# A change to a kernel

A Trainium2 kernel in raw Bass for eight cores. Each change is traced through the code before it is run; then its result is given, and at the end why.

## The inputs

From the reference program:

~~~python
D_MODEL = 1024
BATCH = 8
SEQ = 4096
DEPTH = 2
N_MIXERS = 2
D_FF = 2816
CONV_WIDTH = 31
ATTN_GROUPS = ((128, 1), (512, 4), (2048, 16))
N_GROUPS = len(ATTN_GROUPS)
HEADS_PER_GROUP = 8
HEAD_DIM = 128
QKV_COLS = N_GROUPS * 3 * HEADS_PER_GROUP * HEAD_DIM
ATTN_OUT = HEADS_PER_GROUP * HEAD_DIM
ATTN_BLOCK = 128
NORM_EPS = 1e-6
N_CONV_LAYERS = (DEPTH + N_MIXERS - 1) // N_MIXERS
N_ATTN_LAYERS = DEPTH // N_MIXERS
kernel_name = "hybrid_conformer_conv_dilated_attn_macaron"
def setup_inputs(seed: int = 0) -> dict:
    key = jax.random.key(seed)
    ks = jax.random.split(key, 16)
    nrm = lambda k, shape, scale: jax.random.normal(k, shape, jnp.float32) * scale
    return {
        "x": nrm(ks[0], (BATCH, SEQ, D_MODEL), 1.0),
        "norm_g": 1.0 + nrm(ks[1], (DEPTH, 3, D_MODEL), 0.02),
        "ffn_w_in": nrm(ks[2], (DEPTH, 2, D_MODEL, 2 * D_FF), D_MODEL ** -0.5),
        "ffn_w_out": nrm(ks[3], (DEPTH, 2, D_FF, D_MODEL), D_FF ** -0.5),
        "conv_w_pw1": nrm(ks[4], (N_CONV_LAYERS, D_MODEL, 2 * D_MODEL), D_MODEL ** -0.5),
        "conv_b_pw1": nrm(ks[5], (N_CONV_LAYERS, 2 * D_MODEL), 0.01),
        "conv_w_dw": nrm(ks[6], (N_CONV_LAYERS, CONV_WIDTH, D_MODEL), CONV_WIDTH ** -0.5),
        "conv_b_dw": nrm(ks[7], (N_CONV_LAYERS, D_MODEL), 0.01),
        "conv_norm_g": 1.0 + nrm(ks[8], (N_CONV_LAYERS, D_MODEL), 0.02),
        "conv_w_pw2": nrm(ks[9], (N_CONV_LAYERS, D_MODEL, D_MODEL), D_MODEL ** -0.5),
        "conv_b_pw2": nrm(ks[10], (N_CONV_LAYERS, D_MODEL), 0.01),
        "attn_w_qkv": nrm(ks[11], (N_ATTN_LAYERS, D_MODEL, QKV_COLS), D_MODEL ** -0.5),
        "attn_q_norm": 1.0 + nrm(ks[12], (N_ATTN_LAYERS, N_GROUPS, HEAD_DIM), 0.02),
        "attn_k_norm": 1.0 + nrm(ks[13], (N_ATTN_LAYERS, N_GROUPS, HEAD_DIM), 0.02),
        "attn_w_o": nrm(ks[14], (N_ATTN_LAYERS, ATTN_OUT, D_MODEL), ATTN_OUT ** -0.5),
    }
~~~

## The kernel

This version passes the check below. Parts that the changes do not touch are left out, as marked.

~~~python
import collections
import contextlib
import numpy as np
import concourse.bass as bass
import concourse.mybir as mybir
from concourse.bass_utils import run_bass_kernel_spmd
F32 = mybir.dt.float32
BF16 = mybir.dt.bfloat16
AF = mybir.ActivationFunctionType
ALU = mybir.AluOpType
P = 128
D = 1024
DC = 8
FF = 2816
FC = 22
T = 512
NHEAD = 8
DIL = (1, 4, 16)
EPS = 1e-6
CW = 31
NEG = -30000.0
# ... lines 22 to 28 stand in the diff
STQ = "act"
class Res:
    __slots__ = ("w", "r")
# ... lines 32 to 34 left out
def mkres(n):
    return [Res() for _ in range(n)]
# ... lines 37 to 40 left out
class Prog:
    ENG = ("pe", "act", "dve", "pool", "sp")
    def __init__(self, nc):
        self.nc = nc
        self.sem = {e: nc.alloc_semaphore(name="cs_" + e) for e in self.ENG if e != "sp"}
# ... lines 46 to 54 left out
    def op(self, eng, fn, reads=(), writes=(), inc=True, chan=None, chain=False):
# ... lines 56 to 75 left out
        for k, (s, v) in evs.items():
            if eng != "sp" and s is self.sem[eng]:
# ... lines 78 to 82 left out
            waits.append((s, v))
# ... lines 84 to 95 left out
        self.q[eng].append((waits, fn, incs))
# ... lines 97 to 105 left out
    def barrier(self):
        evs = []
        for e in self.ENG:
            if e != "sp" and self.cnt[e] > 0:
                evs.append((self.sem[e], self.cnt[e]))
        for c in self.chans:
            if c.n > 0:
                evs.append((c.sem, c.n * 16))
        for e in self.ENG:
            waits = []
            for s, v in evs:
                if e != "sp" and s is self.sem[e]:
# ... lines 118 to 121 left out
                waits.append((s, v))
            self.q[e].append((waits, None, None))
# ... lines 124 to 143 left out
class Bank:
    def __init__(self, t):
        self.t = t
        self.res = Res()
class WStream:
    def __init__(self, K, kind, slots, plan):
        self.K = K
        self.kind = kind
        self.slots = slots
        self.sres = mkres(len(slots))
# ... lines 154 to 164 left out
    def acquire(self):
        k = self.pos
        self.pos += 1
        assert k < self.released + len(self.slots)
        self.K.wforce(self, k)
        n = len(self.slots)
        return self.slots[k % n], self.sres[k % n]
    def release(self):
        self.released += 1
# ... lines 174 to 178 left out
    def issue(self):
        K = self.K
        pg = K.pg
# ... lines 182 to 184 left out
        idx = self.plan[k]
        slot, sres, ch = self.slots[s], self.sres[s], self.chs[s]
        conv = K.convA if self.kind == "A" else K.convB
        scr = K.wA if self.kind == "A" else K.wB
        scr_res = K.wA_res if self.kind == "A" else K.wB_res
        nel = 2048 if self.kind == "A" else K.srcB(idx)[1] * 128
        if idx in conv:
# ... lines 192 to 202 left out
        st = K.load_part(self.kind, idx, k0, k1)
        def finish(age0=len(K.loads)):
            K.cast_part(slot[:, k0 * w:k1 * w], st, (k1 - k0) * w, sres)
            if last:
# ... lines 207 to 213 stand in the diff
            conv.add(idx)
            self.part = 0
            self.filled += 1
        else:
            self.part += 1
class Kern:
# ... lines 220 to 226 stand in the diff
        self.stage_i = 0
        self.conv_i = 0
        self.cst_i = 0
        self.loads = collections.deque()
        self.bg = collections.deque()
        self.bg2 = collections.deque()
# ... lines 233 to 239 stand in the diff
        self.build()
    def srcA(self, idx):
        if idx < 88:
# ... lines 243 to 247 left out
        if idx < 120:
            g, hh = divmod(idx - 96, 8)
            return self.d_qkv, g * 3072 + hh * 128, g * 3072 + 1024 + hh * 128
        g, pr = divmod(idx - 120, 4)
# ... lines 252 to 266 left out
    def load_part(self, kind, idx, k0, k1):
        pg = self.pg
        s = self.stage_i % NST
        self.stage_i += 1
        st, stres, ch = self.stageF[s], self.stage_res[s], self.stage_ch[s]
        if kind == "A":
            src, ca, cb = self.srcA(idx)
            sv = src.rearrange("(a p) c -> p a c", p=P)
# ... lines 275 to 282 left out
        else:
            src, kc, c0 = self.srcB(idx)
            sv = src.rearrange("(a p) c -> p a c", p=P)
            stv = st[:, 0:(k1 - k0) * 128].rearrange("p (a c) -> p a c", c=128)
            pg.op("sp", lambda e: e.dma_start(out=stv, in_=sv[:, k0:k1, c0:c0 + 128]), writes=[stres], chan=ch)
        return s
# ... lines 289 to 300 stand in the diff
            return act
        if oth.wants():
            return oth
        return act if act.wants() else None
    def blocked(self, ws):
# ... lines 306 to 312 stand in the diff
        while True:
            ws = self.pick()
            if ws is None or self.blocked(ws):
# ... lines 316 to 318 left out
        while k not in ws.done:
# ... lines 320 to 325 left out
    def preconv(self):
# ... lines 327 to 333 left out
        for kind, idx in items:
            conv = self.convA if kind == "A" else self.convB
            scr = self.wA[idx] if kind == "A" else self.wB[idx]
            sres = self.wA_res[idx] if kind == "A" else self.wB_res[idx]
# ... lines 338 to 340 left out
            for k0 in range(0, kc, pn):
# ... lines 342 to 353 left out
                st, stres = self.stageF[s], self.stage_res[s]
# ... lines 355 to 373 left out
    def tick(self, n=1):
        self.wpump()
        self.pump(n)
        self.pump2()
    def drain(self, tag=None):
# ... lines 379 to 387 stand in the diff
        nc, pg, S, NT = self.nc, self.pg, self.S, self.NT
        op = pg.op
# ... lines 390 to 403 left out
        self.d_out = nc.dram_tensor("out", [S, D], F32, kind="ExternalOutput").ap()
        wA = nc.dram_tensor("wA", [NA, P, 2048], BF16).ap()
        wB = nc.dram_tensor("wB", [NB, P, FF], BF16).ap()
# ... lines 407 to 412 left out
        self.qk_s = nc.dram_tensor("qk_s", [3, 2, NHEAD, P, S], BF16).ap()
        self.v_s = nc.dram_tensor("v_s", [3, S, D], BF16).ap()
# ... lines 415 to 417 left out
        self.dgs_res = mkres(16)
        up_d = nc.dram_tensor("up_d", [2, DC, P, 512], BF16).ap()
        hs_d = nc.dram_tensor("hs_d", [2, DC, P, 512], BF16).ap()
        self.up_d = [[up_d[s][c] for c in range(DC)] for s in range(2)]
        self.hs_d = [[hs_d[s][c] for c in range(DC)] for s in range(2)]
        self.up_res = [mkres(DC) for _ in range(2)]
        self.hs_res = [mkres(DC) for _ in range(2)]
        self.att_res = Res()
# ... lines 426 to 433 stand in the diff
            self.vcol = sb("vcol", [P, DC, NVR], F32)
            self.g32 = sb("g32", [P, DC, 6], F32)
            self.cbias = sb("cbias", [P, 32], F32)
            self.cgain = sb("cgain", [P, 32], F32)
            self.qkcol = sb("qkcol", [P, 6], F32)
            self.epsc = sb("epsc", [P, 2], F32)
# ... lines 440 to 442 left out
            with contextlib.ExitStack() as es:
# ... lines 444 to 472 left out
                op("dve", lambda e: e.tensor_scalar(out=self.g32[:, :, 0:6], in0=self.vcol[:, :, 0:6], scalar1=float(np.sqrt(D)),
                                                    scalar2=None, op0=ALU.mult), reads=[self.c_res], writes=[self.c_res])
                pg.barrier()
# ... lines 476 to 497 stand in the diff
                        self.bg2.append(self.preconv())
                    self.ffn_pair(0, 1)
# ... lines 500 to 503 left out
                self.drain()
                while self.bg2:
                    self.pump2()
                self.flush_stores(0)
                pg.barrier()
# ... lines 509 to 520 stand in the diff
                self.ch_xin = [pg.chan(f"xin3_{i}") for i in range(3)]
                self.aot = [self.sbp(f"aot{i}", [P, NHEAD, T], BF16) for i in range(2)]
                self.aot_res = mkres(2)
                self.ch_ao = [pg.chan(f"aoin{i}") for i in range(2)]
                planA, planB = [], []
# ... lines 526 to 538 left out
                for i in range(NT):
# ... lines 540 to 544 left out
                    self.bg.append((("out", i), self.store_out(i % 3, i)))
                self.drain()
# ... lines 547 to 553 stand in the diff
        self.xT = [sbp(f"xT{i}", [P, DC, T], F32) for i in range(ns)]
        self.xT_res = [mkres(DC) for _ in range(ns)]
        self.sq = [sbp(f"sq{i}", [P, T], F32) for i in range(2)]
        self.sq_res = mkres(2)
        self.sq_i = 0
        self.acc = [sbp(f"acc{i}", [P, T], F32) for i in range(2)]
        self.acc_res = mkres(2)
        self.accb = [sbp(f"accb{i}", [P, T], BF16) for i in range(2)]
# ... lines 562 to 569 stand in the diff
        self.Gflat = [sbp(f"G{i}", [P, FC * T], BF16) for i in range(ng)]
        self.G = [g[:, :].rearrange("p (j t) -> p j t", t=T) for g in self.Gflat]
        self.cvf = [g[:, 0:16 * T].bitcast(F32).rearrange("p (c t) -> p c t", t=T) for g in self.Gflat]
        self.G_res = [mkres(FC) for _ in range(ng)]
        self.sg = [sbp(f"sg{i}", [P, T], F32) for i in range(2)]
        self.sg_res = mkres(2)
        self.sg_i = 0
    def alloc_phase1(self):
        sbp, pg = self.sbp, self.pg
# ... lines 579 to 581 left out
        NU = 32 * UW
        flat = sbp("cbuf", [P, 2 * NU + 4 * 2304], BF16)
        self.up = [flat[:, s * NU:(s + 1) * NU].rearrange("p (g m) -> p g m", m=UW) for s in range(2)]
        self.up_res_sb = [mkres(DC) for _ in range(2)]
        self.ctabw = flat[:, NU:NU + 2304].bitcast(F32)
        self.cpat = flat[:, NU + 2304:NU + 2368].bitcast(F32)
        self.ctab_res = Res()
        self.dg = [flat[:, 2 * NU + k * 2304:2 * NU + (k + 1) * 2304] for k in range(4)]
        self.dg_res = mkres(4)
# ... lines 591 to 605 stand in the diff
        self.vst_ch = [pg.chan(f"vst{i}") for i in range(4)]
        self.vst_i = 0
        self.ust = [sbp(f"ust{i}", [P, T], BF16) for i in range(4)]
        self.ust_res = mkres(4)
        self.ust_ch = [pg.chan(f"ust{i}") for i in range(4)]
        self.ust_i = 0
        self.up_ch = [[pg.chan(f"up{s}_{i}") for i in range(2)] for s in range(2)]
        self.hp_ch = [[pg.chan(f"hp{s}_{i}") for i in range(2)] for s in range(2)]
        self.hr_ch = [[pg.chan(f"hr{s}_{i}") for i in range(2)] for s in range(2)]
        self.halo = sbp("halo", [P, 32, 8], BF16)
        self.halo_res = Res()
# ... lines 617 to 620 left out
    def build_dg(self):
        op = self.pg.op
        op("sp", lambda e: e.dma_start(out=self.ctabw, in_=self.d_ctab[:, 0:1152]), writes=[self.ctab_res], chan=self.ch_ctab)
        op("sp", lambda e: e.dma_start(out=self.cpat, in_=self.d_ctab[:, 1216:1248]), writes=[self.ctab_res], chan=self.ch_ctab)
# ... lines 625 to 633 stand in the diff
            op(STQ, lambda e, k=k, c=c: e.dma_start(out=self.dg_s[c], in_=self.dg[k]),
               reads=[self.dg_res[k]], writes=[self.dgs_res[c]], chan=self.dg_ch[k])
            yield
    def load_dg(self):
        k = self.dg_i % 4
# ... lines 639 to 645 stand in the diff
        gres = self.G_res[s]
        op("sp", lambda e: e.dma_start(out=xtm, in_=self.d_x[i * T:(i + 1) * T, :].rearrange("(p b) d -> p b d", b=4)),
# ... lines 648 to 650 left out
        for dc in range(DC):
            b = self.bank()
            for tb in range(4):
                op("pe", lambda e, b=b, dc=dc, tb=tb: e.transpose(out=b.t[:, tb * 128:(tb + 1) * 128],
                                                                  in_=xtm[:, tb, dc * 128:(dc + 1) * 128],
                                                                  identity=self.ident_f[:, :]),
                   reads=gres, writes=[b.res], inc=(tb == 3))
            op("dve", lambda e, b=b, dc=dc: e.tensor_copy(out=self.xT[s][:, dc, :], in_=b.t[:, :]),
               reads=[b.res], writes=[self.xT_res[s][dc]])
# ... lines 660 to 668 stand in the diff
                   reads=self.xT_res[s], writes=[self.xs_res[i]], chan=self.ch_xs[s])
    def store_out(self, s, i):
        op = self.pg.op
        for tb in range(4):
# ... lines 673 to 687 left out
            dst = self.d_out[i * T:(i + 1) * T, :].rearrange("(p b) d -> b p d", b=4)[tb]
# ... lines 689 to 696 left out
    def stat_chunk(self, a, src, src_res, dc):
# ... lines 698 to 705 left out
        dst, dres = (self.accb[a], self.accb_res[a]) if dc == DC - 1 else (acc, self.acc_res[a])
        op("pool", lambda e: e.tensor_tensor(out=dst[:, :], in0=acc[:, :], in1=sq[:, :], op=ALU.add),
           reads=[self.acc_res[a], self.sq_res[k]], writes=[dres])
    def stat_close(self, a, lead=1, poly=False):
# ... lines 710 to 716 stand in the diff
                op("pe", lambda e, q=q: e.matmul(b.t[:, 0:128], self.blk_b[:, :], self.accb[a][:, q * 128:(q + 1) * 128],
                                                 start=(q == 0), stop=(q == 3)),
                   reads=[self.accb_res[a], self.c_res], writes=[b.res], inc=(q == 3))
# ... lines 720 to 725 left out
        dst, dres = self.rstd[k], self.rstd_res[k]
        op("act", lambda e: e.activation(out=dst[:, 0:n], in_=b.t[:, 0:n], func=AF.Ln, bias=self.epsc[:, 0:1]),
           reads=[b.res, self.c_res], writes=[dres])
# ... lines 729 to 743 stand in the diff
        for dc in range(DC):
            op("pe", lambda e, dc=dc: e.matmul(b.t[:, :], sv[:, dc, half * 128:(half + 1) * 128], h[:, dc, :],
                                               start=(dc == 0), stop=(dc == DC - 1)),
               reads=[sres, h_res[dc]], writes=[b.res], inc=(dc == DC - 1))
    def order(self, n, lead):
        seq = [(0, k) for k in range(lead)]
        for k in range(n):
            seq.append((1, k))
            if k + lead < n:
                seq.append((0, k + lead))
        return seq
    def ffn_in(self, gs, h, h_res, slot, sres, j):
        op = self.pg.op
        sv = slot[:, :].rearrange("p (a c) -> p a c", c=256)
        bg, bu = self.bank(), self.bank()
# ... lines 759 to 766 left out
    def ffn_out(self, gs, s, slot, sres, dc):
        op = self.pg.op
        xT, xres = self.xT[s], self.xT_res[s]
        sv = slot[:, :].rearrange("p (a c) -> p a c", c=128)
# ... lines 771 to 777 left out
    def ffn_pair(self, li, gnext):
        held = {}
        self.active = "A"
        for s, j in self.order(FC, 3):
            if j == 0:
                self.drain(("norm", s))
# ... lines 784 to 789 left out
        self.active = "B"
        st = [None, None]
        for s, dc in self.order(DC, 2):
# ... lines 793 to 803 left out
    def ffn3(self, s, hs):
        self.drain(("norm", s))
        self.active = "A"
        for j in range(FC):
            slot, sres = self.wsA.acquire()
# ... lines 809 to 811 left out
        self.active = "B"
        for dc in range(DC):
            slot, sres = self.wsB.acquire()
# ... lines 815 to 817 left out
    def pw1(self, s, c, slot, sres):
        op = self.pg.op
        h, h_res = self.h[s], self.h_res[s]
        sv = slot[:, :].rearrange("p (a c) -> p a c", c=256)
# ... lines 822 to 828 left out
        ui = self.ust_i % 4
        self.ust_i += 1
        ust = self.ust[ui]
# ... lines 832 to 853 stand in the diff
        up, ur = self.up[s], self.up_res_sb[s][c]
        b = self.bank()
        for q in range(4):
            hc = 2 * c + q // 2
            dg = self.dg[hc % 4].rearrange("p (q l c) -> p q l c", q=2, l=LAG)
# ... lines 859 to 863 left out
        cres = [self.G_res[s][2 * c], self.G_res[s][2 * c + 1]]
        cv = self.cvf[s][:, c, :]
        op("dve", lambda e: e.tensor_tensor(out=cv.rearrange("p (q m) -> p q m", q=4), in0=b.t[:, :].rearrange("p (q m) -> p q m", q=4),
# ... lines 867 to 872 stand in the diff
        held = {}
        for _ in range(4):
            self.load_dg()
        st = []
        late = collections.deque()
# ... lines 878 to 887 left out
        for s, c in self.order(DC, 3):
            if c == 0:
                self.drain(("norm", s))
# ... lines 891 to 901 left out
        while late:
            late.popleft()()
        conv(DC - 1)
# ... lines 905 to 919 stand in the diff
        op = self.pg.op
# ... lines 921 to 944 stand in the diff
        xT, xres = self.xT[s], self.xT_res[s]
        a = self.new_stat()
        for dc in range(DC):
            slot, sres = self.wsB.acquire()
            sv = slot[:, 0:DC * 128].rearrange("p (a c) -> p a c", c=128)
# ... lines 950 to 957 left out
        self.bg.append((("norm", s), self.norm_h(a, s, s, 2, 2 if s == 0 else 1)))
    def qk_unit(self, s, i, g, hh, slot, sres):
# ... lines 960 to 1023 stand in the diff
        def rows(dc, tb):
            hd = h[:, dc, :]
            if g < 2:
                return hd[:, tb * 128:(tb + 1) * 128]
            return hd.rearrange("x (n b) -> x b n", b=4)[:, tb]
        for t2 in range(2):
            b = self.bank()
            for q in range(2):
                tb = t2 * 2 + q
                for dc in range(DC):
                    op("pe", lambda e, b=b, dc=dc, tb=tb, q=q: e.matmul(
                        b.t[:, q * 256:(q + 1) * 256], rows(dc, tb), sv[:, dc, :],
                        start=(dc == 0), stop=(dc == DC - 1)),
                       reads=[sres, h_res[dc]], writes=[b.res], inc=(dc == DC - 1 and q == 1))
            outv = self.vst[k][:, t2 * 2:t2 * 2 + 2, :]
            inv = b.t[:, :].rearrange("p (q c) -> p q c", c=256)
            op("dve", lambda e, outv=outv, inv=inv: e.tensor_copy(out=outv, in_=inv), reads=[b.res], writes=[self.vst_res[k]])
        c0 = pr * 256
        def store():
# ... lines 1043 to 1065 stand in the diff
            if s == 0:
                held[k] = self.wsA.acquire()
            kind, g, u = units[k]
# ... lines 1069 to 1085 stand in the diff
        op = self.pg.op
        s, k = i % 3, i % 2
        op("sp", lambda e: e.dma_start(out=self.xT[s][:, :, :].rearrange("p a t -> p (a t)"), in_=self.xs[i]),
# ... lines 1089 to 1095 left out
    def wo(self, i):
        op = self.pg.op
        s, k = i % 3, i % 2
        self.drain(("load", i))
        self.active = "B"
        xT, xres = self.xT[s], self.xT_res[s]
        a = self.new_stat()
        for dc in range(DC):
            slot, sres = self.wsB.acquire()
            sv = slot[:, 0:DC * 128].rearrange("p (a c) -> p a c", c=128)
# ... lines 1106 to 1116 left out
    def attention(self):
        nc, pg, S = self.nc, self.pg, self.S
        op = pg.op
        sbp = self.sbp
# ... lines 1121 to 1131 left out
        NBUF = 3
# ... lines 1133 to 1193 left out
        for hh in range(NHEAD):
# ... lines 1195 to 1292 left out
    mask = np.concatenate([cur, prev], axis=1).astype(np.float32)
    return ident, mask
# ... lines 1295 to 1301 stand in the diff
                lag = 4 * l + s - p
                if 0 <= lag < CW:
                    tab[:, :, l, s] = w_dw[CW - 1 - lag].reshape(32, 32).T
        cst[rows, 0:1152] = tab.reshape(32, 1152)
# ... lines 1306 to 1312 stand in the diff
    ident, mask = host_consts()
    vrow = np.concatenate([
# ... lines 1315 to 1343 left out
    res = run_bass_kernel_spmd(k.nc, maps, core_ids=list(range(8)))
    out = np.stack([np.asarray(r["out"], dtype=np.float32) for r in res.results], axis=0)
    return out
~~~

## The check

Each version is built for the chip and then run in the instruction-level simulator with its race detector on. The run must end, and the outputs must be finite and agree with the reference within bounds. A version can fail by a data race, a semaphore race, a deadlock, NaN or inf, wrong values, a read of memory that it has not written, or a refusal by the build. The simulator fills memory that was never written with NaN and refuses most reads of bytes that still belong to an earlier tile. The race detector takes semaphore waits and drains, with what follows from them, as order. Queue order serves between TensorE's matmuls and transposes, except in the row-tile case below; on another engine it does not order a compute instruction's write after an earlier compute instruction's read, whatever the distance. It also counts as data races, when nothing orders them, two engines on one PSUM bank and 32-partition quadrant, reads included; two matmuls from different row tiles of one tiling mode into one bank and quadrant; and two Pool instructions in which different Q7 cores both read or both write the same 16 partitions, the cores being counted from each operand's start partition. A wait on an engine's compute instruction covers its earlier compute instructions. Most reads of SBUF or PSUM bytes last written under another tensor's name are refused, padding included.

## Change 1, to the kernel above

~~~diff
--- before.py
+++ after.py
@@ -22,7 +22,8 @@
 NVR = 11
 LAG = 9
 UW = 136
-NST = 4
+NST = 5
+NDEF = 6
 NA = 132
 NB = 48
 SAME_ENGINE_SYNC = True
@@ -207,7 +208,7 @@
                 self.done.add(k)
                 K.flush_stores(1)
                 c = K.next_cst()
-                K.pending_stores.append(lambda: pg.op(STQ, lambda e: e.dma_start(out=scr[idx][:, 0:nel], in_=slot[:, 0:nel]),
+                K.pending_stores.append(lambda: pg.op("sp", lambda e: e.dma_start(out=scr[idx][:, 0:nel], in_=slot[:, 0:nel]),
                                                       reads=[sres], writes=[scr_res[idx]], chan=c))
         K.loads.append([0, finish])
         if last:
@@ -220,7 +221,7 @@
     def __init__(self, S=4096):
         self.S = S
         self.NT = S // T
-        self.nc = bass.Bass("TRN2", target_bir_lowering=False)
+        self.nc = bass.Bass("TRN2", target_bir_lowering=False, dynamic_dma_scratch_size=1024)
         self.pg = Prog(self.nc)
         self.convA = set()
         self.convB = set()
@@ -233,7 +234,7 @@
         self.pending_stores = []
         self.qstores = []
         self.pend = None
-        self.pend_b = None
+        self.defer = collections.deque()
         self.qk_i = 0
         self.active = "A"
         self.pre = {}
@@ -289,12 +290,7 @@
     def cast_part(self, out, s, n, sres):
         pg = self.pg
         st, stres = self.stageF[s], self.stage_res[s]
-        ce = ("dve", "act", "dve", "pool", "act")[self.conv_i % 5]
-        self.conv_i += 1
-        if ce == "act":
-            pg.op("act", lambda e: e.activation(out=out, in_=st[:, 0:n], func=AF.Identity), reads=[stres], writes=[sres])
-        else:
-            pg.op(ce, lambda e: e.tensor_copy(out=out, in_=st[:, 0:n]), reads=[stres], writes=[sres])
+        pg.op("pool", lambda e: e.tensor_copy(out=out, in_=st[:, 0:n]), reads=[stres], writes=[sres])
     def pick(self):
         act, oth = (self.wsA, self.wsB) if self.active == "A" else (self.wsB, self.wsA)
         if act.wants() and (act.margin() < 3 or not oth.wants() or act.part > 0):
@@ -306,7 +302,7 @@
         conv = self.convA if ws.kind == "A" else self.convB
         return ws.plan[ws.filled] not in conv and len(self.loads) >= NST
     def wpump(self):
-        while self.loads and self.loads[0][0] >= 3:
+        while self.loads and self.loads[0][0] >= 2:
             self.loads.popleft()[1]()
         for l in self.loads:
             l[0] += 1
@@ -379,9 +375,12 @@
         while self.bg and (tag is None or any(t == tag for t, _ in self.bg)):
             self.pump(1)
     def bank(self):
-        b = self.banks[self.bank_i % 8]
+        b = self.banks[self.bank_i % self.ring]
         self.bank_i += 1
         return b
+    def sbank(self):
+        self.sb_i += 1
+        return self.banks[6 + self.sb_i % 2]
     def dram_in(self, name, shape, dt=F32):
         return self.nc.dram_tensor(name, list(shape), dt, kind="ExternalInput").ap()
     def build(self):
@@ -426,8 +425,11 @@
         self.ao_res = Res()
         with contextlib.ExitStack() as top:
             sb = lambda name, shape, dt: top.enter_context(nc.sbuf_tensor(name, list(shape), dt))
-            self.banks = [Bank(top.enter_context(nc.psum_tensor(f"bank{i}", [P, 512], F32))) for i in range(8)]
+            self.ps = top.enter_context(nc.psum_tensor("bank", [P, 4096], F32))
+            self.banks = [Bank(self.ps[:, i * 512:(i + 1) * 512]) for i in range(8)]
             self.bank_i = 0
+            self.sb_i = 0
+            self.ring = 6
             self.ident_f = sb("ident_f", [P, P], F32)
             self.ones_b = sb("ones_b", [P, P], BF16)
             self.blk_b = sb("blk_b", [P, P], BF16)
@@ -476,22 +478,25 @@
                 pg.emit()
             with contextlib.ExitStack() as es:
                 self.sbp = lambda name, shape, dt: es.enter_context(nc.sbuf_tensor("p1_" + name, list(shape), dt))
-                self.alloc_common(2, 2)
+                self.alloc_common(2, 2, 3)
                 self.alloc_phase1()
                 planA, planB = [], []
-                for _ in range(NT // 2):
+                for p in range(NT // 2):
                     planA += list(range(0, 22)) + list(range(88, 96))
+                    if p > 0:
+                        planA += list(range(132 - NDEF, 132))
                     planB += list(range(0, 8)) + 2 * list(range(32, 40))
                     planA += list(range(22, 44)) + list(range(44, 66))
                     planB += list(range(8, 16)) + list(range(16, 24))
                     planA += list(range(96, 132))
+                planA += list(range(132 - NDEF, 132))
                 self.wsA = WStream(self, "A", self.slotsA, planA)
                 self.wsB = WStream(self, "B", self.slotsB, planB)
                 self.wpump()
                 self.bg.append((("load", 0), self.load_x(0, 0)))
-                self.bg.append((("norm", 0), self.norm_x(0)))
+                self.bg.append((("norm", 0), self.norm_x(0, 0)))
                 self.bg.append((("load", 1), self.load_x(1, 1)))
-                self.bg.append((("norm", 1), self.norm_x(1)))
+                self.bg.append((("norm", 1), self.norm_x(1, 1)))
                 self.bg2.append(self.build_dg())
                 for i in range(0, NT, 2):
                     if i == 2:
@@ -509,12 +514,15 @@
                 pg.emit()
             with contextlib.ExitStack() as es:
                 self.sbp = lambda name, shape, dt: es.enter_context(nc.sbuf_tensor("p2_" + name, list(shape), dt))
+                self.ring = 8
                 self.attention()
+                self.ring = 6
+                self.bank_i = 0
                 pg.barrier()
                 pg.emit()
             with contextlib.ExitStack() as es:
                 self.sbp = lambda name, shape, dt: es.enter_context(nc.sbuf_tensor("p3_" + name, list(shape), dt))
-                self.alloc_common(3, 1)
+                self.alloc_common(3, 1, 2)
                 self.otm = self.sbp("otm", [P, 4, D], F32)
                 self.otm_res = mkres(4)
                 self.ch_out = [pg.chan(f"xout3_{i}") for i in range(4)]
@@ -547,7 +555,7 @@
                 self.flush_stores(0)
                 pg.barrier()
                 pg.emit()
-    def alloc_common(self, ns, ng):
+    def alloc_common(self, ns, ng, nh):
         sbp, pg = self.sbp, self.pg
         self.slotsA = [sbp(f"slotA{i}", [P, 2048], BF16) for i in range(6)]
         self.slotsB = [sbp(f"slotB{i}", [P, FF], BF16) for i in range(3)]
@@ -562,8 +570,11 @@
         self.accb_res = mkres(2)
         self.acc_i = 0
         self.acc_open = [False, False]
-        self.h = [sbp(f"h{i}", [P, DC, T], BF16) for i in range(2)]
-        self.h_res = [mkres(DC) for _ in range(2)]
+        self.hbuf = [sbp(f"h{i}", [P, DC, T], BF16) for i in range(nh)]
+        self.hbuf_res = [mkres(DC) for _ in range(nh)]
+        self.h = self.hbuf[0:2]
+        self.h_res = self.hbuf_res[0:2]
+        self.hsel = (0, 1, nh - 1)
         self.rstd = [sbp(f"rstd{i}", [P, T], F32) for i in range(2)]
         self.rstd_res = mkres(2)
         self.rstd_i = 0
@@ -591,15 +602,14 @@
         self.dg_ch = [pg.chan(f"dg{i}") for i in range(4)]
         self.dg_i = 0
         q0 = 2 * NU
-        self.r2 = [flat[:, q0 + i * 1024:q0 + (i + 1) * 1024].bitcast(F32) for i in range(3)]
-        self.r2_res = mkres(3)
-        q0 += 3072
+        self.r2 = [flat[:, q0 + i * 2048:q0 + (i + 1) * 2048].bitcast(F32) for i in range(2)]
+        self.r2_res = mkres(2)
+        q0 += 4096
         self.vst = [flat[:, q0 + i * 1024:q0 + (i + 1) * 1024].rearrange("p (b d) -> p b d", d=256) for i in range(4)]
         self.vst_res = mkres(4)
-        q0 += 4096
-        self.sqh = [flat[:, q0 + i * 512:q0 + (i + 1) * 512] for i in range(3)]
-        self.sqh_res = mkres(3)
-        self.qst = [flat[:, i * 512:(i + 1) * 512] for i in range(3)]
+        self.sqh = [flat[:, i * 1024:(i + 1) * 1024] for i in range(2)]
+        self.sqh_res = mkres(2)
+        self.qst = [flat[:, 2048 + i * 1024:2048 + (i + 1) * 1024] for i in range(3)]
         self.qst_res = mkres(3)
         self.qst_ch = [pg.chan(f"qst{i}") for i in range(3)]
         self.qst_i = 0
@@ -625,9 +635,9 @@
         yield
         for c in range(16):
             k = c % 4
-            op("pool", lambda e, k=k, c=c: e.tensor_tensor(out=self.dg[k].rearrange("p (a b) -> p a b", b=32),
-                                                           in0=self.cpat.unsqueeze(1).to_broadcast([P, 72, 32]),
-                                                           in1=self.ctabw[:, c * 72:(c + 1) * 72].unsqueeze(2).to_broadcast([P, 72, 32]),
+            op("pool", lambda e, k=k, c=c: e.tensor_tensor(out=self.dg[k].rearrange("p (a b s) -> p a b s", b=32, s=4),
+                                                           in0=self.cpat.unsqueeze(1).unsqueeze(3).to_broadcast([P, 18, 32, 4]),
+                                                           in1=self.ctabw[:, c * 72:(c + 1) * 72].rearrange("p (l s) -> p l s", s=4).unsqueeze(2).to_broadcast([P, 18, 32, 4]),
                                                            op=ALU.mult),
                reads=[self.ctab_res], writes=[self.dg_res[k]])
             yield
@@ -639,7 +649,7 @@
         c = self.dg_i % 16
         self.dg_i += 1
         self.pg.op("sp", lambda e: e.dma_start(out=self.dg[k], in_=self.dg_s[c]),
-                   reads=[self.dgs_res[c]], writes=[self.dg_res[k]] + self.r2_res + self.vst_res + self.sqh_res, chan=self.dg_ch[k])
+                   reads=[self.dgs_res[c]], writes=[self.dg_res[k]] + self.r2_res + self.vst_res, chan=self.dg_ch[k])
     def load_x(self, s, i):
         op = self.pg.op
         xtm = self.x_tm[s]
@@ -660,9 +670,9 @@
             self.stat_chunk(a, self.xT[s][:, dc, :], [self.xT_res[s][dc]], dc)
             yield
         self.pre[s] = yield from self.stat_close(a)
-    def norm_x(self, s):
+    def norm_x(self, s, hb):
         rstd, rres = self.pre[s]
-        self.scale_h(s, s, 0, rstd, rres)
+        self.scale_h(s, self.hbuf[hb], self.hbuf_res[hb], 0, rstd, rres)
         yield
     def store_xs(self, s, i):
         self.pg.op(STQ, lambda e: e.dma_start(out=self.xs[i], in_=self.xT[s][:, :, :].rearrange("p a t -> p (a t)")),
@@ -710,7 +720,7 @@
         op = self.pg.op
         for _ in range(lead):
             yield
-        b = self.bank()
+        b = self.sbank()
         n = 128 if poly else T
         if poly:
             for q in range(4):
@@ -729,15 +739,15 @@
         op("act", lambda e: e.activation(out=dst[:, 0:n], in_=dst[:, 0:n], func=AF.Exp, scale=-0.5),
            reads=[dres], writes=[dres])
         return dst, dres
-    def scale_h(self, s, hs, gi, rstd, rres):
+    def scale_h(self, s, h, h_res, gi, rstd, rres):
         for dc in range(DC):
-            self.pg.op("dve", lambda e, dc=dc: e.scalar_tensor_tensor(out=self.h[hs][:, dc, :], in0=self.xT[s][:, dc, :],
+            self.pg.op("dve", lambda e, dc=dc: e.scalar_tensor_tensor(out=h[:, dc, :], in0=self.xT[s][:, dc, :],
                                                                       scalar=self.g32[:, dc, gi:gi + 1], in1=rstd[:, :],
                                                                       op0=ALU.mult, op1=ALU.mult),
-                       reads=[self.xT_res[s][dc], rres, self.c_res], writes=[self.h_res[hs][dc]])
+                       reads=[self.xT_res[s][dc], rres, self.c_res], writes=[h_res[dc]])
     def norm_h(self, a, s, hs, gi, lead=1):
         rstd, rres = yield from self.stat_close(a, lead)
-        self.scale_h(s, hs, gi, rstd, rres)
+        self.scale_h(s, self.h[hs], self.h_res[hs], gi, rstd, rres)
         yield
     def mm8(self, b, sv, half, h, h_res, sres):
         op = self.pg.op
@@ -832,22 +842,20 @@
         op("dve", lambda e: e.scalar_tensor_tensor(out=ust[:, :], in0=ba.t[:, :], scalar=self.vcol[:, c, 6:7],
                                                    in1=self.sg[k][:, :], op0=ALU.add, op1=ALU.mult),
            reads=[ba.res, self.sg_res[k], self.c_res], writes=[self.ust_res[ui]])
-        dst = self.up_d[s][c].rearrange("(p k) (q m) -> q k p m", p=4, q=4)
-        for q in range(4):
-            op("sp", lambda e, q=q: e.dma_start(out=dst[q], in_=ust[32 * q:32 * q + 32, :].rearrange("k (p m) -> k p m", p=4)),
-               reads=[self.ust_res[ui]], writes=[self.up_res[s][c]], chan=self.ust_ch[ui], chain=(q > 0))
+        op(STQ, lambda e: e.dma_start(out=self.up_d[s][c], in_=ust[:, :]),
+           reads=[self.ust_res[ui]], writes=[self.up_res[s][c]], chan=self.ust_ch[ui])
     def up_read(self, s, c):
         op = self.pg.op
         up = self.up[s]
-        w = [self.up_res_sb[s][c]] + (self.qst_res if s == 0 else [self.ctab_res])
-        src, sr = (self.halo, self.halo_res) if s == 0 else (None, self.up_res_sb[0][c])
+        w = [self.up_res_sb[s][c], self.ctab_res] + self.qst_res + self.sqh_res
         if s == 0:
             op("pool", lambda e: e.tensor_copy(out=up[:, 4 * c:4 * c + 4, 0:8], in_=self.halo[:, 4 * c:4 * c + 4, :]),
                reads=[self.halo_res], writes=w)
         else:
             op("pool", lambda e: e.tensor_copy(out=up[:, 4 * c:4 * c + 4, 0:8], in_=self.up[0][:, 4 * c:4 * c + 4, 128:136]),
                reads=[self.up_res_sb[0][c]], writes=w)
-        op("sp", lambda e: e.dma_start(out=up[:, 4 * c:4 * c + 4, 8:136], in_=self.up_d[s][c].rearrange("p (q m) -> p q m", q=4)),
+        src = self.up_d[s][c].rearrange("(q k) (p m) -> (k p) q m", q=4, p=4)
+        op("sp", lambda e: e.dma_start(out=up[:, 4 * c:4 * c + 4, 8:136], in_=src),
            reads=[self.up_res[s][c]], writes=w, chan=self.up_ch[s][c % 2])
     def conv_chunk(self, s, c, a):
         op = self.pg.op
@@ -867,6 +875,9 @@
                                             in1=self.cbias[:, 4 * c:4 * c + 4].unsqueeze(2).to_broadcast([P, 4, 128]), op=ALU.add),
            reads=[b.res, self.c_res], writes=cres)
         self.stat_chunk(a, cv, cres, c)
+        op("pool", lambda e: e.tensor_tensor(out=cv.rearrange("p (q m) -> p q m", q=4), in0=cv.rearrange("p (q m) -> p q m", q=4),
+                                             in1=self.cgain[:, 4 * c:4 * c + 4].unsqueeze(2).to_broadcast([P, 4, 128]), op=ALU.mult),
+           reads=cres + [self.c_res], writes=cres)
     def conv_pair(self):
         op = self.pg.op
         self.active = "A"
@@ -905,15 +916,18 @@
         op("pool", lambda e: e.tensor_copy(out=self.halo[:, :, :], in_=self.up[1][:, :, 128:136]),
            reads=self.up_res_sb[1], writes=[self.halo_res])
         self.drain()
-        gens = []
-        for s in range(2):
-            gens.append(self.conv_norm(st[s], s))
+        gens = [self.conv_norm(st[s], s) for s in range(2)]
         for g in gens:
             next(g)
-        self.active = "B"
+        self.active = "A" if self.defer else "B"
         for s in range(2):
             for _ in gens[s]:
                 pass
+            for _ in range(3):
+                if self.defer:
+                    self.defer.popleft()()
+                    self.tick()
+        self.active = "B"
         for s in range(2):
             self.conv_out(s)
     def conv_norm(self, a, s):
@@ -921,24 +935,26 @@
         rstd, rres = yield from self.stat_close(a, 0, True)
         yield
         cvf, up = self.cvf[s], self.up[s]
-        reads = collections.deque()
+        late = collections.deque()
         for c in range(DC):
             cres = [self.G_res[s][2 * c], self.G_res[s][2 * c + 1]]
-            for q in range(4):
-                gq = 4 * c + q
-                op("dve", lambda e, c=c, q=q, gq=gq: e.scalar_tensor_tensor(
-                    out=cvf[:, c, q * 128:(q + 1) * 128], in0=cvf[:, c, q * 128:(q + 1) * 128], scalar=self.cgain[:, gq:gq + 1],
-                    in1=rstd[:, 0:128], op0=ALU.mult, op1=ALU.mult),
-                   reads=cres + [rres, self.c_res], writes=cres)
-            op("act", lambda e, c=c: e.activation(out=up[:, 4 * c:4 * c + 4, 8:136],
-                                                  in_=cvf[:, c, :].rearrange("p (q m) -> p q m", q=4), func=AF.Silu),
+            cv = cvf[:, c, :].rearrange("p (q m) -> p q m", q=4)
+            op("dve", lambda e, cv=cv: e.tensor_tensor(out=cv, in0=cv, in1=rstd[:, 0:128].unsqueeze(1).to_broadcast([P, 4, 128]),
+                                                       op=ALU.mult),
+               reads=cres + [rres], writes=cres)
+            op("act", lambda e, c=c, cv=cv: e.activation(out=up[:, 4 * c:4 * c + 4, 8:136], in_=cv, func=AF.Silu),
                reads=cres, writes=[self.up_res_sb[s][c]])
-            dst = self.hs_d[s][c].rearrange("(q k) (p m) -> p k q m", q=4, p=4)
-            for p in range(4):
-                op(STQ, lambda e, c=c, p=p, dst=dst: e.dma_start(out=dst[p], in_=up[32 * p:32 * p + 32, 4 * c:4 * c + 4, 8:136]),
-                   reads=[self.up_res_sb[s][c]], writes=[self.hs_res[s][c]], chan=self.hp_ch[s][c % 2], chain=(p > 0))
-            op("sp", lambda e, c=c: e.dma_start(out=self.h[s][:, c, :], in_=self.hs_d[s][c]),
-               reads=[self.hs_res[s][c]], writes=[self.h_res[s][c]], chan=self.hr_ch[s][c % 2])
+            while late:
+                late.popleft()()
+            def move(c=c):
+                dst = self.hs_d[s][c].rearrange("(q k) (p m) -> (k p) q m", q=4, p=4)
+                op(STQ, lambda e: e.dma_start(out=dst, in_=up[:, 4 * c:4 * c + 4, 8:136]),
+                   reads=[self.up_res_sb[s][c]], writes=[self.hs_res[s][c]], chan=self.hp_ch[s][c % 2])
+                op("sp", lambda e: e.dma_start(out=self.h[s][:, c, :], in_=self.hs_d[s][c]),
+                   reads=[self.hs_res[s][c]], writes=[self.h_res[s][c]], chan=self.hr_ch[s][c % 2])
+            late.append(move)
+        while late:
+            late.popleft()()
     def conv_out(self, s):
         op = self.pg.op
         h, h_res = self.h[s], self.h_res[s]
@@ -960,64 +976,59 @@
         op = self.pg.op
         h, h_res = self.h[s], self.h_res[s]
         sv = slot[:, :].rearrange("p (a c) -> p a c", c=256)
-        for which in range(2):
-            b1 = self.bank()
-            self.mm8(b1, sv, which, h, h_res, sres)
-            k = self.qk_i % 3
-            self.qk_i += 1
-            op("act", lambda e, k=k, b=b1: e.activation(out=self.sqh[k], in_=b.t[:, :], func=AF.Square),
-               reads=[b1.res], writes=[self.sqh_res[k]])
-            if self.pend is not None:
-                self.pend()
-                self.pend = None
-            def tail(k=k, b1=b1, which=which):
-                b2 = self.bank()
-                op("pe", lambda e: e.matmul(b2.t[:, :], self.ones_b[:, :], self.sqh[k], start=True, stop=True),
-                   reads=[self.sqh_res[k], self.c_res], writes=[b2.res])
-                r2, r2r = self.r2[k], self.r2_res[k]
-                op("act", lambda e: e.activation(out=r2, in_=b2.t[:, :], func=AF.Ln, bias=self.epsc[:, 1:2]),
-                   reads=[b2.res, self.c_res], writes=[r2r])
-                def stage_b():
-                    op("act", lambda e: e.activation(out=r2, in_=r2, func=AF.Exp, scale=-0.5),
-                       reads=[r2r], writes=[r2r])
-                    qi = self.qst_i % 3
-                    self.qst_i += 1
-                    col = which * 3 + g
-                    if g == 2:
-                        ov = self.qst[qi].rearrange("x (b n) -> x n b", b=4)
-                        iv = b1.t[:, :].rearrange("x (n b) -> x n b", b=4)
-                        rv = r2.rearrange("x (n b) -> x n b", b=4)
-                    elif g == 0:
-                        ov = self.qst[qi].rearrange("x (m p) -> x p m", p=4)
-                        iv = b1.t[:, :].rearrange("x (p m) -> x p m", p=4)
-                        rv = r2.rearrange("x (p m) -> x p m", p=4)
-                    else:
-                        ov, iv, rv = self.qst[qi], b1.t[:, :], r2
-                    op("dve", lambda e: e.scalar_tensor_tensor(out=ov, in0=iv, scalar=self.qkcol[:, col:col + 1], in1=rv,
-                                                               op0=ALU.mult, op1=ALU.mult),
-                       reads=[b1.res, r2r, self.c_res], writes=[self.qst_res[qi]])
-                    while self.qstores:
-                        self.qstores.pop(0)()
-                    self.qstores.append(lambda: op(
-                        STQ, lambda e: e.dma_start(out=self.qk_s[g, which, hh, :, i * T:(i + 1) * T], in_=self.qst[qi]),
-                        reads=[self.qst_res[qi]], chan=self.qst_ch[qi]))
-                prevb = self.pend_b
-                self.pend_b = stage_b
-                if prevb is not None:
-                    prevb()
-            self.pend = tail
+        self.bank_i += self.bank_i % 2
+        bi = self.bank_i % self.ring
+        bq, bk = self.bank(), self.bank()
+        both = self.ps[:, bi * 512:(bi + 2) * 512]
+        self.mm8(bq, sv, 0, h, h_res, sres)
+        if self.pend is not None:
+            self.pend()
+            self.pend = None
+        self.mm8(bk, sv, 1, h, h_res, sres)
+        k = self.qk_i % 2
+        self.qk_i += 1
+        sqh, sqr = self.sqh[k], self.sqh_res[k]
+        r2, r2r = self.r2[k], self.r2_res[k]
+        op("act", lambda e: e.activation(out=sqh, in_=both, func=AF.Square), reads=[bq.res, bk.res], writes=[sqr])
+        def tail():
+            o0, o1 = self.banks[6], self.banks[7]
+            for w, o in ((0, o0), (1, o1)):
+                op("pe", lambda e, w=w, o=o: e.matmul(o.t[:, :], self.ones_b[:, :], sqh[:, w * T:(w + 1) * T], start=True, stop=True),
+                   reads=[sqr, self.c_res], writes=[o.res], inc=(w == 1))
+            op("act", lambda e: e.activation(out=r2, in_=self.ps[:, 3072:4096], func=AF.Ln, bias=self.epsc[:, 1:2]),
+               reads=[o0.res, o1.res, self.c_res], writes=[r2r])
+            op("act", lambda e: e.activation(out=r2, in_=r2, func=AF.Exp, scale=-0.5), reads=[r2r], writes=[r2r])
+            qi = self.qst_i % 3
+            self.qst_i += 1
+            for w, b in ((0, bq), (1, bk)):
+                col = w * 3 + g
+                ov, iv, rv = self.qst[qi][:, w * T:(w + 1) * T], b.t[:, :], r2[:, w * T:(w + 1) * T]
+                if g == 2:
+                    ov = ov.rearrange("x (b n) -> x n b", b=4)
+                    iv = iv.rearrange("x (n b) -> x n b", b=4)
+                    rv = rv.rearrange("x (n b) -> x n b", b=4)
+                elif g == 0:
+                    ov = ov.rearrange("x (m p) -> x p m", p=4)
+                    iv = iv.rearrange("x (p m) -> x p m", p=4)
+                    rv = rv.rearrange("x (p m) -> x p m", p=4)
+                op("dve", lambda e, ov=ov, iv=iv, rv=rv, col=col: e.scalar_tensor_tensor(
+                    out=ov, in0=iv, scalar=self.qkcol[:, col:col + 1], in1=rv, op0=ALU.mult, op1=ALU.mult),
+                   reads=[b.res, r2r, self.c_res], writes=[self.qst_res[qi]])
+            dst = self.qk_s[g, :, hh, :, i * T:(i + 1) * T].rearrange("w e t -> e w t")
+            self.put_store(lambda: op(
+                "sp", lambda e: e.dma_start(out=dst, in_=self.qst[qi].rearrange("e (w t) -> e w t", w=2)),
+                reads=[self.qst_res[qi]], chan=self.qst_ch[qi]))
+        self.pend = tail
+    def put_store(self, f):
+        while self.qstores:
+            self.qstores.pop(0)()
+        self.qstores.append(f)
     def qk_flush(self):
         if self.pend is not None:
             self.pend()
             self.pend = None
-        if self.pend_b is not None:
-            self.pend_b()
-            self.pend_b = None
-        while self.qstores:
-            self.qstores.pop(0)()
-    def v_unit(self, s, i, g, pr, slot, sres):
-        op = self.pg.op
-        h, h_res = self.h[s], self.h_res[s]
+    def v_unit(self, h, h_res, i, g, pr, slot, sres):
+        op = self.pg.op
         sv = slot[:, :].rearrange("p (a c) -> p a c", c=256)
         k = self.vst_i % 4
         self.vst_i += 1
@@ -1043,23 +1054,24 @@
             if g == 2:
                 for p in range(4):
                     dst = self.v_s[2].rearrange("(b p i a) c -> p i a b c", b=4, p=4, i=self.NT)[p][i][:, :, c0:c0 + 256]
-                    op(STQ, lambda e, p=p, dst=dst: e.dma_start(out=dst, in_=self.vst[k][32 * p:32 * p + 32, :, :]),
+                    op("sp", lambda e, p=p, dst=dst: e.dma_start(out=dst, in_=self.vst[k][32 * p:32 * p + 32, :, :]),
                        reads=[self.vst_res[k]], chan=self.vst_ch[k], chain=(p > 0))
                 return
             if g == 0:
                 dst = self.v_s[0, i * T:(i + 1) * T, c0:c0 + 256].rearrange("(m p) c -> m p c", p=4)
             else:
                 dst = self.v_s[1].rearrange("(p i m) c -> i m p c", p=4, i=self.NT)[i][:, :, c0:c0 + 256]
-            op(STQ, lambda e: e.dma_start(out=dst, in_=self.vst[k]), reads=[self.vst_res[k]], chan=self.vst_ch[k])
-        while self.qstores:
-            self.qstores.pop(0)()
-        self.qstores.append(store)
+            op("sp", lambda e: e.dma_start(out=dst, in_=self.vst[k]), reads=[self.vst_res[k]], chan=self.vst_ch[k])
+        self.put_store(store)
     def qkv_pair(self, i):
         self.active = "A"
         held = {}
         units = [(0, g, hh) for g in range(3) for hh in range(NHEAD)] + [(1, g, pr) for g in range(3) for pr in range(4)]
         nxt = i + 2 < self.NT
-        for s, k in self.order(len(units), 3):
+        n = len(units)
+        seq = [(s, k) for s, k in self.order(n, 3) if not (s == 1 and k >= n - NDEF)]
+        ha, hb, hc = self.hsel
+        for s, k in seq:
             if k == 0:
                 self.drain(("norm", s))
                 self.store_xs(s, i + s)
@@ -1069,17 +1081,31 @@
             if kind == 0:
                 self.qk_unit(s, i + s, g, u, held[k][0], held[k][1])
             else:
-                if self.pend is not None or self.pend_b is not None:
-                    self.qk_flush()
-                self.v_unit(s, i + s, g, u, held[k][0], held[k][1])
-            if s == 1:
+                self.qk_flush()
+                self.v_unit(self.h[s], self.h_res[s], i + s, g, u, held[k][0], held[k][1])
+            if s == 1 or k >= n - NDEF:
                 self.wsA.release()
             if kind == 1 and u == 0 and g == 0 and nxt:
                 self.bg.append((("load", s), self.load_x(s, i + 2 + s)))
-            if k == len(units) - 1 and nxt:
-                self.drain(("load", s))
-                self.bg.append((("norm", s), self.norm_x(s)))
+                if s == 1:
+                    self.bg.append((("norm", 0), self.norm_x(0, hc)))
             self.tick(1 if kind == 1 else 0)
+        if nxt:
+            self.drain()
+            self.bg.append((("norm", 1), self.norm_x(1, ha)))
+        def late(g, u, h=self.h[1], h_res=self.h_res[1]):
+            slot, sres = self.wsA.acquire()
+            self.v_unit(h, h_res, i + 1, g, u, slot, sres)
+            self.wsA.release()
+        for kind, g, u in units[n - NDEF:]:
+            self.defer.append(lambda g=g, u=u: late(g, u))
+        self.hsel = (hc, ha, hb)
+        self.h = [self.hbuf[hc], self.hbuf[ha]]
+        self.h_res = [self.hbuf_res[hc], self.hbuf_res[ha]]
+        if not nxt:
+            while self.defer:
+                self.defer.popleft()()
+                self.tick()
         while self.qstores:
             self.qstores.pop(0)()
     def load_a(self, i):
@@ -1295,7 +1321,7 @@
 def conv_table(w_dw, b_dw, norm_g):
     cst = np.zeros((P, 1376), np.float32)
     for p in range(4):
-        rows = slice(32 * p, 32 * p + 32)
+        rows = slice(p, P, 4)
         tab = np.zeros((32, 32, LAG, 4), np.float32)
         for l in range(LAG):
             for s in range(4):
@@ -1306,7 +1332,7 @@
         cst[rows, 1152:1184] = b_dw.reshape(32, 32).T
         cst[rows, 1184:1216] = norm_g.reshape(32, 32).T
         cst[rows, 1216:1248] = np.eye(32, dtype=np.float32)
-        cst[rows, 1248 + 32 * p:1280 + 32 * p] = 1.0
+        cst[rows, 1248 + p:1376:4] = 1.0
     return cst
 def make_in_maps(inputs, n_cores=8, S=4096):
     f = lambda a: np.ascontiguousarray(np.asarray(a, dtype=np.float32))
~~~

### Trace

1. The diff, hunk by hunk:
 - Constants: NST 4→5, NDEF=6.
 - Scratch stores of converted weights move to the sp queue.
 - The DMA scratch becomes 1024.
 - `pend_b` gives way to `defer`. Casts go to pool only, with age 2.
 - `bank()` rings over 6 banks and `sbank()` uses banks 6/7. One PSUM tensor is sliced into 8 banks.
 - planA gains 6 repeated entries (126..131) per pair. `hbuf` holds 3 buffers in phase 1.
 - r2, vst, sqh and qst are laid out anew in `flat`. The dg column order changes to (l b s).
 - `load_dg` drops sqh from its writes. `scale_h` takes its buffer as an argument.
 - The up/hs DMAs use partition order (k p). The gain multiply moves to pool.
 - Deferred v units run inside `conv_pair`. `qk_unit` works on a bank pair. v stores go on sp.
 - `qkv_pair` skips (1, k>=30) and changes its releases. The host table uses rows `p::4`.

2. Space in phase 1, in bytes per partition:
 - slotsA 24576, slotsB 16896, xT 32768, sq 4096, acc 4096, accb 2048, h 24576, rstd 4096, G 45056, sg 4096.
 - cbuf (8704+9216)*2 = 35840, ust 4096, halo 512.
 - These sum to 202752. Printed constants add about 1.9 KiB. The staging size is in left-out lines, so the total cannot be formed. The room is 229376 less the scratch, and the freed scratch (about 15 KiB) exceeds the added h (8192) plus one stage if that is 4096. Nothing printed refuses it.

3. Does the new partition order agree on all sides? Row 4k+p of `up` takes DRAM element (q*32+k)*512 + p*128 + m. For fixed q that is (4k+p)*128, so (k p) merges to one stride. Table rows `slice(p, P, 4)` put channel k at row 4k+p. dg columns are now 4b+s, so outputs land in the same order. `cst[rows, 1248 + p:1376:4]` gives the matching same-p block matrix. This is consistent.

4. Is the two-bank view right? `self.bank_i += self.bank_i % 2` makes bank_i even, so bi is 0, 2 or 4, and bi+2 <= 6. `both` covers bq and bk, and Square lists both as reads. The tail writes banks 6/7 under their own `res`, and ps[:, 3072:4096] is exactly those banks. The Trainium skill says trn2 may read several PSUM banks in one instruction. Unit 1 takes 2,3 while unit 0's 0,1 await the tail.

5. Can `sbank` clash with a tail across a yield? Norm generators are drained whole at k==0, and qk units tick with 0. The load generators appended at unit 24 need over eight pumps before `stat_close`. By then the last qk unit (1,23) is past and later v units flush. No overlap is seen.

6. Overlays. sqh is 0..2048 and qst is 2048..5120, against up[0] 0..4352, and up[1]/ctab from 4352. `up_read` now lists `ctab_res`, `qst_res` and `sqh_res` for both s. In the other direction, the hs stores feed the h loads, which feed `conv_out` matmuls and then the norms, all before the first qk write. r2 plus vst take 8192 of dg's 9216 elements. A deferred v unit writes vst after the last conv matmul: its DVE copy waits on a later PE matmul, and a wait on PE covers the earlier ones. Closed.

7. h rotation. In pair 0 hsel=(0,1,2). norm 0 goes to hbuf2 and norm 1 to hbuf0, while the deferred units hold hbuf1 through the default `h=self.h[1]`, evaluated before the reassignment. Pair 1 has h=[2,0] and hsel=(2,0,1). hbuf1 is next written in its qkv, after the deferred units ran. Sound.

8. Do the plan and the acquires match? Per pair: 22 FFN, 8 pw1, then (p>0) 6 deferred, 44 FFN, 36 qkv. `conv_pair` pops 3+3 after pw1. The last pair pops its six at once against the final appended six. The counts agree.

9. Now the releases. `order(36,3)` without (1,k>=30) ends: (1,27), (0,30), (1,28), (0,31), (1,29), (0,32), (0,33), (0,34), (0,35). The slot of unit k is taken at (0,k) and still needed at (1,k) for k<30. The release line is `if s == 1 or k >= n - NDEF: self.wsA.release()`, and `release` only adds 1 to a counter. It names no slot.

10. Count relative to qkv unit 0. At a middle trip, after (1,10), released is 11 and slots 0..10 are finished, which is right. After (1,27), released is 28. At (0,30), k>=30, so released is 29. That says position 28 is free, but (1,28) has not been traced and `held[28]` is still that slot.

11. Is the slot refilled in the gap? `acquire` asserts `k < self.released + len(self.slots)`, with six slots, so the window is released+6. `wants()` stands in left-out lines. Read with the same window, position 34 becomes fillable at released 29, and 34 and 28 share a slot (difference 6). The release is followed by `self.tick(1 if kind == 1 else 0)`, whose first call is `wpump()`. That loops until `pick` gives None or a stream is blocked, and `pick` ends by returning `act` whenever it wants.

12. Pair 0: these weights are unconverted. The cast that writes the slot waits for `self.loads[0][0] >= 2`, which comes at the third pump after the load, behind (1,28). For (1,29), position 35 becomes fillable after (1,28)'s release and its cast is late as well. Pair 0 may come out right.

13. Pair 1 onward: every index is in `conv` (unit 34 is index 130, added in pair 0), so `blocked` is false and no staging is needed. Lines 192-202 are left out, but this branch can only bring the scratch copy into the slot. The write is recorded against `sres` after the readers so far, (0,28). Then (1,28) reads with `sres` and duly waits for the new bytes. The order is clean, so there is no race, yet the contents are unit 34's weights.

14. Next: (1,28) releases, giving 30, so position 35 fills slot 29. (0,31) then gives 31. (1,29) reads unit 35's weights. Units 28 and 29 are v of group 1, pr 0 and 1; units 34 and 35 are group 2, pr 2 and 3. Four of the eight heads of group 1 get wrong v for tiles 3, 5 and 7. At (0,32)..(0,35) no earlier unit is owed, so the fault stops there.

15. Remaining places. `put_store` keeps at most one pending store, and qst and vst have 3 and 4 buffers. The end of `qkv_pair` pops it before the next `load_dg`. The pool gain multiply has SBUF operands only and follows the stat reads through `cres`. Both are fine.

16. Weighing. No race, deadlock or refusal was found. The early release at (0,30) is met on every schedule, since it is fixed when the program is built, subject to `wants()` using the asserted window. It should yield finite but wrong v rows from the second pair on. The remaining doubt is that hidden window, and whether averaging in attention keeps the error inside the bounds. The forecast is wrong values.

Verdict before the run: it gives wrong values (chance of passing: 14 in 100).

### Result

The version failed with a data race.

~~~text
RaceCondition: Single-core race (core 0)
WRITE(p1_h0) without proper synchronization with prior op READ(p1_h0) which is PE instruction #1974, but this WRITE is only synchronized with PE instructions through #1973. The current op is SDMA packets on HWDGE queue of SP (qSPDynamicHW) engines 0,1,2,3,4,5,6,7,8,9,10,11,12,13,14,15 (#263 on engine 0).
Prior Instruction I-2369 :  PE Matmult out=[dt.float32@bank_set+1536:[[4096, 128], [1, 512]]] in=[dt.bfloat16@p1_h0_set:[[4096, 128], [1, 512]], dt.bfloat16@p1_slotB2_set:[[2816, 128], [1, 128]]] start_tensor_calc=True stop_tensor_calc=False tile_size=(128, 128) tile_position=(0, 0) 
Current Instruction I-41477 :  SP DMACopy out=[dt.bfloat16@p1_h0_set:[[4096, 128], [1, 512]]] in=[dt.bfloat16@hs_d_set+524288:[[512, 128], [1, 512]]] queue=qSPDynamicHW mode=Copy oob_is_err=True cce_op=AluOpType.bypass single_packet=False ant_dge_precooked=True  update:S[hr1_0_37]+=16
~~~

## Trying a fix

The refused write fills `p1_h0` at offset 0 from `hs_d` + 524288, that is 8*128*512, so s=1, c=0, on channel `hr1_0`. In pair 0, `self.h[1]` is `p1_h1`, and `h_res[1]` records that. But `op` only queues `fn`, and the lambda in `move` looks up `self.h` when it is called at emit. The added rotation has then run four times and left h = [hbuf2, hbuf0]. The write is emitted to `p1_h0` under the waits for `p1_h1`, so it can reach #1974, likely `conv_out(0)` reading `p1_h0`, knowing PE only through #1973. The tile has to be bound when the op is queued; `move` is the only printed lambda naming `self.h`. Steps 9 to 14 also hold: `release` frees slots by count, so units (0,30) onward must follow (1,29).

~~~diff
--- before.py
+++ after.py
@@ -951,6 +951,7 @@
                 op(STQ, lambda e: e.dma_start(out=dst, in_=up[:, 4 * c:4 * c + 4, 8:136]),
                    reads=[self.up_res_sb[s][c]], writes=[self.hs_res[s][c]], chan=self.hp_ch[s][c % 2])
-                op("sp", lambda e: e.dma_start(out=self.h[s][:, c, :], in_=self.hs_d[s][c]),
-                   reads=[self.hs_res[s][c]], writes=[self.h_res[s][c]], chan=self.hr_ch[s][c % 2])
+                hd, hdr = self.h[s][:, c, :], self.h_res[s][c]
+                op("sp", lambda e: e.dma_start(out=hd, in_=self.hs_d[s][c]),
+                   reads=[self.hs_res[s][c]], writes=[hdr], chan=self.hr_ch[s][c % 2])
             late.append(move)
         while late:
@@ -1070,5 +1071,5 @@
         nxt = i + 2 < self.NT
         n = len(units)
-        seq = [(s, k) for s, k in self.order(n, 3) if not (s == 1 and k >= n - NDEF)]
+        seq = [(s, k) for s, k in self.order(n, 3) if k < n - NDEF] + [(0, k) for k in range(n - NDEF, n)]
         ha, hb, hc = self.hsel
         for s, k in seq:
~~~

The load now writes the buffer whose resource it records, so its waits cover that buffer's readers. The reordered tail acquires positions in plan order and releases 28 and 29 only after (1,28) and (1,29); counts stay 36 acquires less six deferred units, with six slots enough. No space is added. What remains is a fault in left-out lines, such as another lambda naming `self.h`, or in later phases that the first run never reached. Chance of passing: 80 in 100.

The patched version passed the check.

The run confirms that the patched version passes; it was not run on a chip. Binding `hd` and `hdr` cures the fault. The `seq` hunk was not tested alone, and it gives up placing (0,30) and (0,31) between the s=1 units. "must follow (1,29)" is too strong: only their releases must. "36 acquires less six deferred units" is false: `if s == 0:` acquires all 36, and `late` six more. That #1974 is in `conv_out(0)` rests on matmul lines that are left out, though the operands `p1_h0` and `p1_slotB2` in the message point there.

## Why change 1 failed

The rule is that a queued function must name the buffer its dependency was recorded for. `op` stores it with `self.q[eng].append((waits, fn, incs))`, and `pg.emit()` calls it only after all pairs. Before the change `self.h` stayed fixed within the phase, which protected the same lambda.

By the code a chip would be harmed too: pair 0's `conv_out` reads hbuf0 and hbuf1, while the loads land in hbuf2 and hbuf0.

The trace in hindsight. Step 7 went wrong. It closed the rotation with "Sound" after following `self.h` only at recording time and checking one binding, `h=self.h[1]` in `late`. It assumed every user fixes its buffer then, although the `move` lambda, the queueing in `op` and the single `pg.emit()` after the pair loop are printed. Step 16's "No race" falls with it.

Steps 9 to 14 name a second fault, and their count is right by the printed lines. The patched version does not have it: its `seq` puts (1,28) and (1,29) before (0,30). That fault's effect alone was not run, and it rests on `wants()` as step 11 said. Even if real, it would not be a race, so it could not give this message.

To carry over. When a change starts to rebind an attribute such as `self.h` in a program that queues functions and emits them later, check every queued lambda that reads the attribute: its address is taken at emission, its dependency at recording.
